# A change to a kernel

A Trainium2 kernel in Tile. Each change is traced through the code before it is run; then its result is given, and at the end why.

## The inputs

From the reference program:

~~~python
D_MODEL = 1024
BATCH = 1
SEQ = 512
DEPTH = 1
GRID_W = 64
CTX_LEN = 256
N_Q_HEADS = 8
N_KV_HEADS = 2
HEAD_DIM = 64
GROUP = N_Q_HEADS // N_KV_HEADS
ATTN_DIM = N_Q_HEADS * HEAD_DIM
KV_DIM = N_KV_HEADS * HEAD_DIM
CONV_DIM = D_MODEL - ATTN_DIM
MIX_DIM = ATTN_DIM + CONV_DIM
CONV_K = 3
OFF_K = ATTN_DIM
OFF_V = OFF_K + KV_DIM
OFF_B = OFF_V + KV_DIM
OFF_C = OFF_B + CONV_DIM
OFF_U = OFF_C + CONV_DIM
MIX_IN_DIM = OFF_U + CONV_DIM
D_FF = 2816
N_MOD = 9
ROPE_THETA = 10000.0
Q_BLOCK = 128
ATTN_SCALE = HEAD_DIM ** -0.5
EPS = 1e-6
CHUNK = 64
N_META = 16
DN_HEADS = 8
DN_DK = 128
DN_DV = 256
DN_CONV = 4
DN_QK = DN_HEADS * DN_DK
DN_V = DN_HEADS * DN_DV
SB_HEADS = 8
SB_DH = 128
SB_W = SB_HEADS * SB_DH
SB_BLOCK = 128
D_FF_2 = -(-8 * D_MODEL // (3 * 256)) * 256
PROJ_WIDTH = 2 * DN_QK + 2 * DN_V + 2 * DN_HEADS + 3 * SB_W + 2 * D_MODEL
RMS_EPS = 1e-6
L2_EPS = 1e-6
_drawn_inputs = setup_inputs
def setup_inputs(seed=0):
    out = dict(first_inputs(seed))
    for name, value in second_inputs(seed + 1).items():
        if name != "x":
            out[name + "_2"] = value
    return out
def setup_inputs(seed=0):
    import zlib
    import numpy as np
    out = dict(_drawn_inputs(seed))
    spreads = {}
    factors = {'norm_ffn1': 5.793,
     'q_norm': 8.0,
     'k_norm': 8.0,
     'attn_out_norm': 4.316,
     'conv_out_norm': 4.358,
     'norm_ffn2': 6.478,
     'norm_mix_gain_2': 4.062,
     'dn_out_norm_gain_2': 8.0,
     'sb_q_norm_gain_2': 27.492,
     'sb_k_norm_gain_2': 26.957,
     'norm_ffn_gain_2': 12.953}
    for name, (base, spread) in spreads.items():
        noise = np.random.default_rng([zlib.crc32(name.encode()), seed]).standard_normal(out[name].shape)
        drawn = base * np.exp(spread * noise) if base else spread * noise
        out[name] = __import__('jax').numpy.asarray(drawn.astype(out[name].dtype))
    for name, factor in factors.items():
        out[name] = (out[name] * factor).astype(out[name].dtype)
    return out
~~~

## The kernel

This version passes the check below. Parts that the changes do not touch are left out, as marked.

~~~python
from contextlib import ExitStack
import numpy as np
import concourse.bass as bass
import concourse.tile as tile
from concourse import mybir
F32 = mybir.dt.float32
F32R = mybir.dt.float32r
I32 = mybir.dt.int32
AF = mybir.ActivationFunctionType
ALU = mybir.AluOpType
AX = mybir.AxisListType
PSUM = bass.MemoryType.PSUM
P = 128
D = 1024
KD = 8
S = 512
C = 256
NM = 16
T = S + NM
# ... lines 20 to 38 left out
def consts():
# ... lines 40 to 54 left out
    pair = (i % 64) // 2
    cos = np.cos(ang)[:, pair].T.astype(np.float32)
    sin = np.sin(ang)[:, pair].T.astype(np.float32)
# ... lines 58 to 65 left out
def prepare(inp):
# ... lines 67 to 83 left out
    d = {
        "xt": np.ascontiguousarray(a["x"][0].T.reshape(KD, P, S)),
        "ctxt": np.ascontiguousarray(a["ctx"][0].T.reshape(KD, P, C)),
# ... lines 87 to 89 left out
        "wada": np.ascontiguousarray(a["w_ada"][0]),
# ... lines 91 to 95 left out
        "wbd": np.ascontiguousarray(a["w_branch_dn_2"][0].reshape(16, P, D)),
# ... lines 97 to 100 left out
INS = ["xt", "ctxt", "metat", "vec", "cst", "rope", "eye", "wada", "w1i", "w1o", "wmi", "wmo", "w2i", "w2o",
       "win", "wab", "wbd", "wbs", "wo", "w3i", "w3o"]
class K:
    def __init__(self, tc, d, dbg=None):
# ... lines 105 to 108 left out
        self.V, self.A, self.T = tc.nc.vector, tc.nc.scalar, tc.nc.tensor
# ... lines 110 to 121 left out
    def tt(self, out, a, b, op):
        return self.V.tensor_tensor(out=out, in0=a, in1=b, op=op)
    def stt(self, out, a, s, b, op0, op1):
        return self.V.scalar_tensor_tensor(out=out, in0=a, scalar=s, in1=b, op0=op0, op1=op1)
    def ts(self, out, a, s1, op0, s2=None, op1=None):
        if op1 is None:
            return self.V.tensor_scalar(out=out, in0=a, scalar1=s1, scalar2=None, op0=op0)
        return self.V.tensor_scalar(out=out, in0=a, scalar1=s1, scalar2=s2, op0=op0, op1=op1)
    def act(self, out, a, func, bias=0.0, scale=1.0, **kw):
        return self.A.activation(out=out, in_=a, func=func, bias=bias, scale=scale, **kw)
    def split(self, h, l, src):
        self.act(h, src, AF.Copy)
        self.tt(l, src, h.bitcast(F32), ALU.subtract)
    def wload(self, ap, n, pre=None):
        raw = self.perm.tile([P, 1024], F32, name="raw", tag="raw", bufs=3)
        if pre is not None:
            pre(raw)
        else:
            dst = raw[:, :n]
            if len(ap.shape) == 3 and ap.shape[1] * ap.shape[2] == n:
                dst = dst.rearrange("p (a b) -> p a b", b=ap.shape[2])
            self.nc.sync.dma_start(dst, ap)
        wh = self.perm.tile([P, 1024], F32R, name="wh", tag="wh", bufs=self.NW)
        wl = self.perm.tile([P, 1024], F32R, name="wl", tag="wl", bufs=self.NW)
        self.split(wh[:, :n], wl[:, :n], raw[:, :n])
        return wh, wl
    def run(self, jobs, bg=None, ahead=1):
        loaded = {}
        def load(i):
            if i < len(jobs) and i not in loaded:
                loaded[i] = [self.wload(*l) for l in jobs[i][0]]
        for i in range(len(jobs)):
            for j in range(i, i + ahead + 1):
                load(j)
            jobs[i][1](loaded.pop(i))
            if bg:
                bg(i)
    def mm3(self, out, w, y, start, stop):
        outs = out if isinstance(out, list) else [out]
        ys = y if isinstance(y, list) else [y]
        for i, (a, b) in enumerate(((0, 0), (0, 1), (1, 0))):
            for o, yy in zip(outs, ys):
                self.T.matmul(o, lhsT=w[a], rhs=yy[b], start=start and i == 0, stop=stop and i == 2)
    def gemm(self, outs, ws, nk, ys, k0=0, start=True, stop=True):
        for k in range(nk):
            wh, wl = ws[k // 8]
            c = (k % 8) * P
            self.mm3(outs, (wh[:, c:c + P], wl[:, c:c + P]), ys(k0 + k), start and k == 0, stop and k == nk - 1)
    def open_mm(self, bufs=2):
        self.es_mm.close()
        self.mmb = bufs
        self.pmm = self.es_mm.enter_context(self.tc.tile_pool(name="pmm", bufs=1, space=PSUM))
    def mmtile(self):
        return self.pmm.tile([P, 1024], F32, name="mm", tag="mm", bufs=self.mmb)
    def rsqrt(self, out, v, a):
        self.act(a, v, AF.Ln)
        self.act(out, a, AF.Exp, scale=-0.5)
        self.act(a, out, AF.Square)
        self.stt(v, v, -0.5, a, ALU.mult, ALU.mult)
        self.stt(out, v, 1.5, out, ALU.add, ALU.mult)
    def rsqrt_small(self, out, v, a, b):
        self.ts(a.bitcast(I32), v.bitcast(I32), 1, ALU.logical_shift_right)
        self.ts(out.bitcast(I32), a.bitcast(I32), -1.0, ALU.mult, float(0x5F3759DF), ALU.add)
        for _ in range(3):
            self.tt(a, out, out, ALU.mult)
            self.stt(b, v, -0.5, a, ALU.mult, ALU.mult)
            self.stt(out, b, 1.5, out, ALU.add, ALU.mult)
    def pin(self, after):
        with self.tc.issue_after(after.ins):
            return self.A.preload_act_table_set(NEXP)
    def sq_add(self, f, src, lo, hi, pool, scale=1.0):
        if f == 0:
            self.act(self.acc[:, lo:hi], src, AF.Square, scale=scale)
        else:
            q = pool.tile([P, hi - lo], F32, name="sq", tag=f"sq{hi - lo}", bufs=2)
            self.act(q, src, AF.Square, scale=scale)
            self.tt(self.acc[:, lo:hi], self.acc[:, lo:hi], q, ALU.add)
    def r_from_acc(self, r, spans, pool, bank, n=D):
        v = pool.tile([P, 770], F32, name="rv", tag="tg", bufs=1 if pool.name == "m1" else 2)
        a = pool.tile([P, 770], F32, name="ra", tag="tu", bufs=2)
        for i, (ca, cr, k) in enumerate(spans):
            ps = bank()
            self.T.matmul(ps[:, :k], lhsT=self.cs("ones"), rhs=self.acc[:, ca:ca + k], start=True, stop=True)
            self.ts(v[:, cr:cr + k], ps[:, :k], 1.0 / n, ALU.mult, EPS, ALU.add)
            o = slice(cr, cr + k)
            self.rsqrt(r[:, o], v[:, o], a[:, o])
    def make_y(self, k, src, gain, dh, dl):
        self.act(dh, src, AF.Copy, scale=gain)
        self.stt(dl, src, gain, dh.bitcast(F32), ALU.mult, ALU.subtract)
    def ffn(self, kind, w_in, w_out, groups, pool, fin, bg=None, early=None):
        A_, n = kind == "A", (768 if kind == "A" else 512)
        r = self.r
        hid = {}
        gu = {}
        def ys(k):
            y, z = self.yh[k], self.yl[k]
            if kind == "A":
                return [(y[:, :512], z[:, :512]), (self.ych[k], self.ycl[k])]
            if kind == "B":
                return [(y[:, :256], z[:, :256]), (y[:, 256:514], z[:, 256:514])]
# ... lines 222 to 231 stand in the diff
                self.V.tensor_copy(t[:, 512:514], ps[:, 768:770])
            else:
                self.tt(t[:, :512], ps[:, :512], r[:, :512], ALU.mult)
            return t
        parts = [(0, 0, 512, 512)] + ([(514, 512, 256, 513)] if A_ else [])
        def gate(f):
            def go(ws, ps=None):
# ... lines 239 to 245 stand in the diff
            return go
        def up(f, slot):
            def go(ws, ps=None):
# ... lines 249 to 255 stand in the diff
                for c, o, w, b in parts:
                    if kind == "C":
                        self.tt(t[:, c:c + w], t[:, c:c + w], g[:, c:c + w], ALU.mult)
                    else:
                        self.stt(t[:, c:c + w], t[:, c:c + w], t[:, b:b + 1], g[:, c:c + w], ALU.add, ALU.mult)
                    self.split(hh[:, o:o + w], hl[:, o:o + w], t[:, c:c + w])
                hid[f] = (hh, hl)
            return go
        def out(grp, f, last):
            def go(ws):
                ps = self.mmtile()
                pieces = lambda k: [(hid[grp[k]][0][:, o:o + w], hid[grp[k]][1][:, o:o + w]) for _, o, w, _ in parts]
                self.gemm([ps[:, o:o + w] for _, o, w, _ in parts], ws, len(grp), pieces)
                fin(f, ps, last)
            return go
        jobs = []
        for gi, grp in enumerate(groups):
            for i, f in enumerate(grp):
                jobs.append(([(w_in[f], 1024)], gate(f)))
                jobs.append(([(w_in[NF + f], 1024)], up(f, i)))
            for f in range(KD):
                jobs.append(([(w_out[f, :, grp[0]:grp[-1] + 1, :], len(grp) * P)], out(grp, f, gi == len(groups) - 1)))
        if early:
            early(jobs[0][1], jobs[1][1])
            jobs = jobs[2:]
        self.run(jobs, bg)
    def ada_dma(self, raw, m, k):
        return self.nc.sync.dma_start(raw, self.d["wada"][k * P:(k + 1) * P, m * D:(m + 1) * D])
    def ada_out(self, m, dst, src):
        self.tt(dst, src, self.vec("b_ada", m * 8, 8), ALU.add)
    def ada_pe(self, m, pool, psum, halves):
        ps = [psum.tile([P, 512], F32, name="ap", tag="b0", bufs=2) for _ in range(2)]
        for k in range(KD):
            if k % 5 < 3:
                raw = self.perm.tile([P, 1024], F32, name="raw", tag="raw", bufs=3)
            else:
                raw = pool.tile([P, 1024], F32, name="araw", tag="araw", bufs=2)
            self.last_load = self.ada_dma(raw, m, k)
            for h, (wh, wl) in enumerate(halves(k)):
                self.split(wh, wl, raw[:, h * 512:(h + 1) * 512])
                for i, w in enumerate((wh, wl)):
                    self.T.matmul(ps[h][:4], lhsT=self.csr4[:, k, :], rhs=w, start=k == 0 and i == 0, stop=k == KD - 1 and i == 1)
            yield
        row = pool.tile([P, 1024], F32, name="row", tag="araw", bufs=2)
        self.act(row[:4, :512], ps[0][:4], AF.Copy)
        self.V.tensor_copy(row[:4, 512:], ps[1][:4])
        tp = psum.tile([P, 512], F32, name="sb", tag="b1", bufs=2)
        t = tp[:, :32].rearrange("p (f c) -> p f c", c=4)
        for f in range(KD):
            self.T.transpose(t[:, f, :], row[:4, f * P:(f + 1) * P], self.cs("ident")[:4, :4])
        for i, dst in enumerate((self.mx, self.mc)):
            self.ada_out(m, dst[:, m, :], t[:, :, i])
            self.tt(dst[:, m, :], dst[:, m, :], t[:, :, 2 + i], ALU.add)
    def ada_dve(self, m, pool, psum):
        n = 2 if m < 5 else 1
        acc = [pool.tile([P, 1024], F32, name="aacc", tag=f"aacc{i}", bufs=1) for i in range(n)]
        for k in range(KD):
            raw = pool.tile([P, 1024], F32, name="araw", tag="araw", bufs=2)
            self.ada_dma(raw, m, k)
            for i in range(n):
                c = self.csil[:, k, i:i + 1]
                if k == 0:
                    self.ts(acc[i], raw, c, ALU.mult)
                else:
                    self.stt(acc[i], raw, c, acc[i], ALU.mult, ALU.add)
            yield
        for i in range(n):
            dst = (self.mx, self.mc)[i]
            t = pool.tile([P, 1024], F32, name="atr", tag="araw", bufs=2)
            self.V.transpose(t, acc[i])
            rd = pool.tile([P, 32], F32, name="ard", tag="ard", bufs=2)
            self.V.tensor_reduce(out=rd, in_=t.rearrange("p (b j) -> p b j", j=32), axis=AX.X, op=ALU.add)
            ps = psum.tile([P, 512], F32, name="aps", tag="b0", bufs=2)
            self.T.matmul(ps[:, :32], lhsT=self.sel, rhs=rd, start=True, stop=True)
            for q in range(4):
                sl = slice(32 * q, 32 * q + 32)
                self.tt(dst[sl, m, :], ps[sl, :32].rearrange("p (t q) -> p t q", q=4)[:, :, q],
                        self.vec("b_ada", m * 8, 8)[sl], ALU.add)
            yield
    def ffn1(self):
        tc, nc = self.tc, self.nc
        with ExitStack() as es:
            pool = es.enter_context(tc.tile_pool(name="f1", bufs=1, side="left", reuse_waits="tile"))
            psum = es.enter_context(tc.tile_pool(name="pf1", bufs=1, space=PSUM))
            self.ctx = [pool.tile([P, C], F32, name="ctx", tag=f"ctx{k}") for k in range(KD)]
            cs = pool.tile([P, 16], F32, name="cs")
            nc.sync.dma_start(self.vect, self.d["vec"])
            nc.sync.dma_start(self.cst[:, :P], self.d["cst"][:, :P])
            self.csil = pool.tile([P, 8, 2], F32, name="csil")
            cc = self.vec("c", 0, 16)
            self.pre = self.pin(self.act(cs, cc, AF.Silu))
            self.V.tensor_copy(self.csil, cs.rearrange("p (c k) -> p k c", c=2))
            self.csr4 = pool.tile([P, 8, 4], F32R, name="csr4")
            self.split(self.csr4[:, :, :2], self.csr4[:, :, 2:], self.csil)
            def slots(k):
                wh = self.perm.tile([P, 1024], F32R, name="wh", tag="wh", bufs=self.NW)
                wl = self.perm.tile([P, 1024], F32R, name="wl", tag="wl", bufs=self.NW)
                return [(wh[:, h * 512:(h + 1) * 512], wl[:, h * 512:(h + 1) * 512]) for h in range(2)]
            def spare(k):
                i = 4 + 2 * (k % 2)
                return [tuple(pool.tile([P, 768], F32R, name=q, tag=f"{q}{i + h}")[:, :512] for q in ("hh", "hl")) for h in range(2)]
            def after_last(ap):
                last = self.last_load
                def dma(raw):
                    with tc.issue_after(last.ins):
                        nc.sync.dma_start(raw, ap)
                return dma
            nc.vector.memset(self.r[:, 512:514], 1.0)
            for _ in self.ada_pe(1, pool, psum, slots):
                pass
            w = [None, None]
            w[0] = self.wload(None, 1024, after_last(self.d["w1i"][0]))
            with tc.issue_after(self.last_load.ins):
                for k in range(KD):
                    nc.sync.dma_start(self.x[k], self.d["xt"][k])
                    nc.sync.dma_start(self.ctx[k], self.d["ctxt"][k])
            w[1] = self.wload(None, 1024, after_last(self.d["w1i"][NF]))
            ga = pool.tile([P, 2, 8], F32, name="ga")
            self.stt(ga[:, 0], self.mx[:, 1, :], 1.0, self.vec("norm_ffn1", 0, 8), ALU.add, ALU.mult)
            self.stt(ga[:, 1], self.mc[:, 1, :], 1.0, self.vec("norm_ffn1", 0, 8), ALU.add, ALU.mult)
            for k in range(KD):
                self.make_y(k, self.x[k], ga[:, 0, k:k + 1], self.yh[k][:, :512], self.yl[k][:, :512])
                self.make_y(k, self.ctx[k], ga[:, 1, k:k + 1], self.ych[k][:, 2:], self.ycl[k][:, 2:])
            nc.sync.dma_start(self.cst[:, P:], self.d["cst"][:, P:NPERM])
            def early(gate, up):
# ... lines 381 to 386 stand in the diff
                for k in range(KD):
                    self.mm3(outs[1], (w[1][0][:, k * P:(k + 1) * P], w[1][1][:, k * P:(k + 1) * P]), ys(k), k == 0, k == KD - 1)
                    next(gen)
                    q = self.acc if k == 0 else pool.tile([P, 770], F32, name="sq", tag="tg" if k % 2 else "tu", bufs=2)
                    self.act(q[:, :512], self.x[k], AF.Square)
# ... lines 392 to 411 stand in the diff
                nc.sync.dma_start(self.sel, self.d["cst"][:, NPERM + P:])
            g2 = pool.tile([P, 2, 8], F32, name="g2")
            g4 = pool.tile([P, 2, 8], F32, name="g4")
            def rest():
                for m in range(2, 9):
                    yield from self.ada_dve(m, pool, psum)
                    if m == 2:
                        self.ts(g2[:, 0], self.mx[:, 2, :], 0.5, ALU.mult)
                        self.ts(g2[:, 1], self.mc[:, 2, :], 0.5, ALU.mult)
                    if m == 4:
                        for i, mm in enumerate((self.mx, self.mc)):
# ... lines 423 to 429 stand in the diff
                self.stt(self.ctx[f], ps[:, 512:768], g2[:, 1, f:f + 1], self.ctx[f], ALU.mult, ALU.add)
                if last:
                    self.dump("x1", f, self.x[f])
                    self.dump("c1", f, self.ctx[f])
                    self.make_y(f, self.x[f], g4[:, 0, f:f + 1], self.yh[f][:, :512], self.yl[f][:, :512])
                    self.make_y(f, self.ctx[f], g4[:, 1, f:f + 1], self.ych[f][:, 2:], self.ycl[f][:, 2:])
                    for i, m in ((0, self.mx), (1, self.mc)):
                        self.split(self.ych[f][:, i:i + 1], self.ycl[f][:, i:i + 1], m[:, 3, f:f + 1])
                        self.V.tensor_copy(self.yh[f][:, 512:514], self.ych[f][:, 0:2].bitcast(F32))
                        self.V.tensor_copy(self.yl[f][:, 512:514], self.ycl[f][:, 0:2].bitcast(F32))
                    self.sq_add(f, self.x[f], 0, 512, pool)
                    self.sq_add(f, self.ctx[f], 512, 768, pool)
            self.ffn("A", self.d["w1i"], self.d["w1o"], [list(range(0, 8)), list(range(8, 15)), list(range(15, 22))],
                     pool, fin, bg, early)
            for _ in gen:
                pass
    def mixer1(self, yc):
        tc, nc = self.tc, self.nc
        r = self.r
        W = self.d["wmi"]
        with ExitStack() as es:
            pool = es.enter_context(tc.tile_pool(name="m1", bufs=1, side="left", reuse_waits="tile"))
            es_p = es.enter_context(ExitStack())
            psum = es_p.enter_context(tc.tile_pool(name="pm1", bufs=1, space=PSUM))
            tg = "s"
            rope = pool.tile([P, 2 * S], F32, name="rope")
            nc.sync.dma_start(rope, self.d["rope"])
            cos, sin = rope[:, :S], rope[:, S:]
            blk = pool.tile([P, P], F32, name="blk")
            nc.sync.dma_start(blk, self.d["cst"][:, NPERM:NPERM + P])
            bank = lambda: psum.tile([P, 512], F32, name=tg, tag=tg, bufs=2)
            self.r_from_acc(r, [(0, 0, 512), (512, 514, 256)], pool, bank)
            nc.vector.memset(r[:, 512:514], 1.0)
            ksh = [pool.tile([P, S + C], F32R, name="ksh", tag=f"ksh{g}") for g in range(2)]
            ksl = [pool.tile([P, S + C], F32R, name="ksl", tag=f"ksl{g}") for g in range(2)]
            qs = [pool.tile([P, S], F32R, name="qs", tag=f"qs{h}") for h in range(8)]
            vs = pool.tile([P, 6, 2, P], F32R, name="vs")
            at = [pool.tile([P, S], F32, name="at", tag=f"at{j}") for j in range(4)]
            tv = pool.tile([P, 770], F32, name="tv")
            sct = [cos, sin, tv[:, :S], pool.tile([P, S], F32, name="sct")]
            v2 = lambda q: q.rearrange("p (a b) -> p a b", a=2)
            def ysA(k):
                return [(self.yh[k][:, :512], self.yl[k][:, :512]), (self.ych[k], self.ycl[k])]
            def ysB(k):
                y, z = self.yh[k], self.yl[k]
                return [(y[:, :256], z[:, :256]), (y[:, 256:514], z[:, 256:514])]
            def kv_in(ws):
                ps = self.mmtile()
                self.gemm([ps[:, :512], ps[:, 512:770]], ws, KD, ysA)
                t = pool.tile([P, 770], F32, name="tg", tag="tg", bufs=1)
                self.tt(t, ps[:, :770], r, ALU.mult)
                o = pool.tile([P, 768], F32, name="ko", tag="to", bufs=2)
                self.act(o[:, :512], t[:, :512], AF.Identity, bias=t[:, 512:513])
                self.act(o[:, 512:], t[:, 514:], AF.Identity, bias=t[:, 513:514])
                return o
            def x_in(ws, out):
                ps = self.mmtile()
                self.gemm([ps[:, :256], ps[:, 512:770]], ws, KD, ysB)
                t = pool.tile([P, 770], F32, name="tg", tag="tg", bufs=1)
                self.V.tensor_copy(t[:, 512:513], ps[:, 768:769])
                self.tt(v2(t[:, :512]), v2(ps)[:, :, :256], v2(r[:, :512]), ALU.mult)
                self.act(out, t[:, :512], AF.Identity, bias=t[:, 512:513])
            def head_norm(o, n, gain):
                q = pool.tile([P, 770], F32, name="tu", tag="tu", bufs=2)
                self.act(q[:, :n], o, AF.Square)
                v = tv
                for c in range(0, n, 512):
                    w = min(512, n - c)
                    ps = bank()
                    self.T.matmul(ps[:, :w], lhsT=blk, rhs=q[:, c:c + w], start=True, stop=True)
                    self.ts(v[:, c:c + w], ps[:, :w], 1.0 / 64, ALU.mult, EPS, ALU.add)
                a = pool.tile([P, 770], F32, name="tu", tag="tu", bufs=2)
                self.rsqrt(q[:, :n], v[:, :n], a[:, :n])
                self.stt(o, o, gain, q[:, :n], ALU.mult, ALU.mult)
            def apply_rope(o):
                q = pool.tile([P, 770], F32, name="tu", tag="tu", bufs=2)[:, :512]
                self.V.stream_shuffle(q, o, [i ^ 1 for i in range(32)])
                self.tt(q, q, sin, ALU.mult)
                self.tt(o, o, cos, ALU.mult)
                self.tt(o, o, q, ALU.add)
            def job_k(ws):
# ... lines 511 to 513 left out
                for g in range(2):
                    a, b = slice(64 * g, 64 * g + 64), slice(64 - 64 * g, 128 - 64 * g)
                    for dst in (a, b):
                        self.act(ksh[g][dst], o[a], AF.Copy)
                    for dst in (a, b):
                        self.tt(ksl[g][dst], o[a], ksh[g][a].bitcast(F32), ALU.subtract)
            def job_v(ws):
                o = kv_in(ws)
                for c0, n in ((0, 4), (4, 2)):
                    ps = psum.tile([P, 512], F32, name="pt", tag="t", bufs=2)
                    for c in range(n):
                        self.T.transpose(ps[:, c * P:(c + 1) * P], o[:, (c0 + c) * P:(c0 + c + 1) * P], self.cs("ident"))
                    src = ps[:, :n * P].rearrange("p (c g d) -> p c g d", c=n, g=2)
                    for g in range(2):
                        self.split(vs[:, c0:c0 + n, g, 0:64], vs[:, c0:c0 + n, g, 64:128], src[:, :, g, :])
            def job_q(j):
                def go(ws):
# ... lines 531 to 534 left out
                    for e in range(2):
                        a, b = slice(64 * e, 64 * e + 64), slice(64 - 64 * e, 128 - 64 * e)
                        t = qs[2 * j + e]
                        self.act(t[a], o[a], AF.Copy)
# ... lines 539 to 546 left out
            psum = es_p.enter_context(tc.tile_pool(name="pm2", bufs=1, space=PSUM))
            tg, ns2 = "t", 1
            p2 = es.enter_context(tc.tile_pool(name="m2", bufs=1, side="right", reuse_waits="tile"))
            def unit(h, half):
                g, e, j = h // 4, h % 2, h // 2
                pr = []
                for qt in range(2):
                    q0 = (half * 2 + qt) * P
                    lq = qs[h][:, q0:q0 + P]
                    sx = psum.tile([P, 1024], F32, name="sx", tag="s2", bufs=ns2)
# ... lines 557 to 560 left out
                    self.V.tensor_reduce(out=st[:, 0:1], in_=sx[:, :768], axis=AX.X, op=ALU.max)
# ... lines 562 to 564 left out
                    self.V.reciprocal(st[:, 6:7], st[:, 3:4])
                    self.act(pt, pt, AF.Copy, scale=st[:, 6:7])
# ... lines 567 to 569 left out
                for c in range(3):
                    ps = psum.tile([P, 512], F32, name="pt", tag="t", bufs=2)
# ... lines 572 to 577 left out
                    self.split(h_, l_, ps)
                    pp.append((h_, l_))
                yield
                ps = psum.tile([P, 512], F32, name="pt", tag="t", bufs=2)
# ... lines 582 to 586 left out
                self.act(tmp[:64], ps[64:, :256], AF.Copy)
# ... lines 588 to 608 left out
            def job_in(nm, j):
                def go(ws):
                    t = p2.tile([P, 514], F32, name=nm, tag=nm, bufs=1) if nm != "cc" else pool.tile([P, 768], F32, name=nm, tag="to", bufs=2)
                    if nm == "cu":
# ... lines 613 to 622 left out
                    elif nm == "cc":
# ... lines 624 to 636 left out
            def normed(src, gain, dst):
                rr = pool.tile([P, 770], F32, name="to", tag="to", bufs=2)
                self.r_from_acc(rr, [(0, 0, 512)], pool, bank, n=512)
                for j in range(4):
                    t = pool.tile([P, 770], F32, name="tu", tag="tu", bufs=2)[:, :512]
                    self.stt(t, src[j], self.vec(gain, j), rr[:, :512], ALU.mult, ALU.mult)
                    self.split(*dst[j], t)
# ... lines 644 to 646 left out
            def job_out(ops, f, last):
                def go(ws):
# ... lines 649 to 651 left out
                    if last:
                        t = pool.tile([P, 770], F32, name="tu", tag="tu", bufs=2)[:, :512]
                        self.tt(t, ps[:, :512], ra[:, :512], ALU.mult)
                    self.stt(self.x[f], t, self.mx[:, 5, f:f + 1], self.x[f], ALU.mult, ALU.add)
                    if last:
                        self.dump("x2", f, self.x[f])
                        self.make_y(f, self.x[f], g7[:, f:f + 1], self.yh[f][:, :512], self.yl[f][:, :512])
                        for i in range(2):
                            self.split(self.yh[f][:, 512 + i:513 + i], self.yl[f][:, 512 + i:513 + i], self.mx[:, 6, f:f + 1])
# ... lines 661 to 665 left out
            ra = pool.tile([P, 770], F32, name="to", tag="to", bufs=2)
            def finish(ws):
                for _ in gen:
                    pass
                self.r_from_acc(ra, [(512, 0, 512)], pool, bank, n=512)
# ... lines 671 to 674 left out
            self.r_from_acc(self.r, [(0, 0, 512)], pool, bank)
    def ffn2(self):
        tc, nc = self.tc, self.nc
        with ExitStack() as es:
# ... lines 679 to 695 left out
            self.act(ms, meta, AF.Square)
            self.sm = self.perm.tile([P, NM], F32, name="sm")
            self.V.tensor_reduce(out=self.sm, in_=ms.rearrange("p k t -> p t k"), axis=AX.X, op=ALU.add)
    def mixer2(self, upto):
        tc, nc, d = self.tc, self.nc, self.d
        es = ExitStack()
        with es:
# ... lines 703 to 714 left out
            p1 = es_1.enter_context(tc.tile_pool(name="p1", bufs=1, side="right", reuse_waits="tile"))
# ... lines 716 to 728 left out
            self.T.matmul(ps[:, :512], lhsT=self.cs("ones"), rhs=self.acc[:, :512], start=True, stop=True)
            self.T.matmul(ps[:, 512:], lhsT=self.cs("ones"), rhs=self.acc[:, 512:], start=True, stop=True)
            self.ts(v[:, NM:], ps[:, :512], 1.0 / D, ALU.mult, EPS, ALU.add)
            ps2 = q1.tile([P, 512], F32, name="z", tag="z", bufs=2)
            self.T.matmul(ps2[:, :NM], lhsT=self.cs("ones"), rhs=self.sm, start=True, stop=True)
            self.ts(v[:, :NM], ps2[:, :NM], 1.0 / D, ALU.mult, EPS, ALU.add)
# ... lines 735 to 737 left out
            self.act(a2[:, NM:], r1[:, NM:], AF.Square)
            self.tt(a2[:, NM:], ps[:, 512:], a2[:, NM:], ALU.mult)
            self.ts(a2[:, NM:], a2[:, NM:], 1.0 / D, ALU.mult, EPS, ALU.add)
# ... lines 741 to 743 left out
            self.V.tensor_copy(R[:, :NM], r1[:, :NM])
# ... lines 745 to 762 left out
            def pre_ab(raw):
                nc.vector.memset(raw, 0.0)
                nc.sync.dma_start(raw.rearrange("p (k c) -> p k c", c=P)[:, :, :16], d["wab"])
            def job_ab(ws):
# ... lines 767 to 774 left out
                self.V.tensor_copy(ab[:, :4], ps[:, :64].rearrange("p (c x) -> p c x", c=4))
                self.V.tensor_copy(ab[:16, 4], ps[:16, 64:80])
# ... lines 777 to 810 left out
            self.V.tensor_copy(col[:, :, :4], ps[:, :10].rearrange("p (a c) -> p a c", a=2)[:, :, :4])
            self.V.tensor_copy(col[:16, :, 4:], ps[:16, :10].rearrange("p (a c) -> p a c", a=2)[:, :, 4:])
# ... lines 813 to 815 left out
            def job_k(h):
                def go(ws):
                    ps = mT()
                    self.gemm([ps[:, :264], ps[:, 512:776]], ws, KD, ysT)
                    src = v2(ps)[:, :, :264]
                    hh = p1.tile([P, T], F32R, name="kh", tag="kh", bufs=2)
                    hl = p1.tile([P, T], F32R, name="kl", tag="kl", bufs=2)
                    self.split(v2(hh), v2(hl), src)
                    q = pu()
                    self.act(v2(q), src, AF.Square)
# ... lines 826 to 829 left out
                    w5 = lambda nm: p1.tile([P, 5], F32, name=nm, tag=nm, bufs=2)
                    nk, rk = w5("nk"), w5("rk")
                    self.V.tensor_copy(nk[:, 4:], col[:, 1, 4:])
# ... lines 833 to 835 left out
                    heads[h].update(k=(hh, hl), rk=rk)
                return go
            def job_q(h):
                def go(ws):
# ... lines 840 to 842 left out
                    self.act(t, ps[:, :512], AF.Copy)
                    self.act(q, t, AF.Square)
# ... lines 845 to 850 left out
                    hh = p1.tile([P, S], F32R, name="qh", tag="qh", bufs=2)
                    hl = p1.tile([P, S], F32R, name="ql", tag="ql", bufs=2)
                    self.split(hh, hl, t)
                    heads[h]["q"] = (hh, hl)
                return go
            def job_sv(h):
                def go(ws):
# ... lines 858 to 860 left out
                    self.act(v2(t), v2(ps)[:, :, :264], AF.Copy)
# ... lines 862 to 866 left out
                    self.split(vh[:, :4], vl[:, :4], ps.rearrange("p (c x) -> p c x", c=4))
                    ps = q1.tile([P, 512], F32, name="z", tag="z", bufs=2)
                    self.T.transpose(ps[:16, :P], t[:, 512:], self.cs("ident"))
                    self.split(vh[:16, 4], vl[:16, 4], ps[:16, :P])
# ... lines 871 to 873 left out
            def scr(nm, m, c0):
                i = turn[nm] = 1 - turn.get(nm, 1)
                return self.x[2 * ("sa", "ls", "lk", "xs").index(nm) + i][:m, c0:]
            def sb_head(h):
# ... lines 878 to 884 left out
                def first(j):
                    m, c0 = min(P, T - P * j), max(0, P * j - NM)
                    z = q1.tile([P, 512], F32, name="z", tag="z", bufs=2)[:m, c0:]
                    self.mm3(z, (kh[:, P * j:P * j + m], kl[:, P * j:P * j + m]), (qh[:, c0:], ql[:, c0:]), True, True)
                    xs, sa, ls, lk = scr("xs", m, c0), scr("sa", m, c0), scr("ls", m, c0), scr("lk", m, c0)
                    self.act(xs, z, AF.Copy, scale=rk[:m, j:j + 1])
# ... lines 891 to 898 left out
                    self.split(lkh, lkl, lk)
                    return m, c0, ls, lkh, lkl
                def second(j, m, c0, ls, lkh, lkl):
# ... lines 902 to 909 left out
                    wh = p1.tile([P, 512], F32R, name="wh", tag="wh", bufs=2)[:m, c0:]
                    wl = p1.tile([P, 512], F32R, name="wl", tag="wl", bufs=2)[:m, c0:]
                    rc = col[:m, 0, j:j + 1]
                    self.act(wh, ls, AF.Copy, scale=rc)
                    self.stt(wl, ls, rc, wh.bitcast(F32), ALU.mult, ALU.subtract)
                    for i, (a, b) in enumerate(((vh, wh), (vh, wl), (vl, wh))):
# ... lines 916 to 924 left out
                self.split(osb[h][0], osb[h][1], pv)
# ... lines 926 to 963 left out
            def job_gd(f):
                def go(ws):
# ... lines 966 to 971 left out
                    self.act(bd[f], t, AF.Copy)
# ... lines 973 to 985 left out
            for f in range(KD):
                self.split(mgh[f], mgl[f], ms[f])
# ... lines 988 to 997 left out
    def delta(self, es, eg, gl, kdl, beta, g5, bd, first, free, tail, last):
# ... lines 999 to 1006 left out
        def bank(tag="d"):
            return qd.tile([P, 512], F32, name=tag, tag=tag, bufs=2)
        def tile_(tag, n, bufs=1, dt=F32):
# ... lines 1010 to 1016 left out
        def conv(ws, wname, j, nj, out, c0):
# ... lines 1018 to 1023 left out
            self.act(u, t[:, c0:c0 + n], AF.Copy, scale=w(0))
# ... lines 1025 to 1052 left out
        def prep(h):
# ... lines 1054 to 1061 left out
            ps = bank()
            self.T.matmul(ps, lhsT=cs("ti"), rhs=G, start=True, stop=True)
            self.act(G, ps, AF.Exp)
            ps = bank()
# ... lines 1066 to 1070 left out
            self.act(u, kt, AF.Square)
            u2 = tile_("cu", T, 2)
            self.act(u2[:, :S], qt, AF.Square)
            ps = bank()
# ... lines 1075 to 1095 left out
            ps = bank()
# ... lines 1097 to 1102 left out
            ps = bank()
# ... lines 1104 to 1109 left out
            LD, X, tmp = self.acc, tile_("X", 256), tile_("xt", 256)
# ... lines 1111 to 1114 left out
            ps = bank()
            for c in range(4):
                self.T.matmul(ps[:, c * P:(c + 1) * P], lhsT=ch(kt, c), rhs=ch(qt, c, 0), start=True, stop=True)
            ps2 = bank()
# ... lines 1119 to 1123 left out
            ps, psm = bank(), bank()
# ... lines 1125 to 1128 left out
            for c in range(4):
                self.act(kd[:, c * P:(c + 1) * P], ps[:, c * P:(c + 1) * P], AF.Copy, scale=kdl[:, c, h:h + 1])
            self.act(kdm[:16], psm[:16, :P], AF.Copy, scale=kdl[:16, 4, h:h + 1])
# ... lines 1132 to 1143 left out
            self.V.tensor_copy(XQ[:68].rearrange("p (c i) -> p c i", i=32), X[:68].rearrange("p (i c) -> p c i", c=8))
# ... lines 1145 to 1155 left out
        def inverse(h):
# ... lines 1157 to 1162 left out
            ps = bank()
            for c in range(4):
                self.T.transpose(c_(ps, c), c_(XT, c), idn)
            self.act(X, ps, AF.Copy)
            self.tt(m3(M), m3(L), bc(cs("m5")), ALU.mult)
            ps = bank()
            for c in range(4):
                self.T.matmul(c_(ps, c), lhsT=c_(M, c), rhs=c_(XT, c), start=True, stop=True)
            self.act(t1, ps, AF.Copy)
            yield
            ps, ps2 = bank(), bank()
# ... lines 1174 to 1180 left out
            ps = bank()
            for c in range(4):
                self.T.matmul(c_(ps, c), lhsT=c_(M, c), rhs=c_(XT, c), start=True, stop=True)
            self.act(t1, ps, AF.Copy)
            ps = bank()
# ... lines 1186 to 1189 left out
        def values(h, half):
# ... lines 1191 to 1195 left out
            ps, psm = bank("e"), bank("e")
# ... lines 1197 to 1199 left out
            for c in range(4):
                self.act(vb[:, c * 256 + half * P:c * 256 + (half + 1) * P], ps[:, c * P:(c + 1) * P], AF.Copy, scale=co[:, c:c + 1])
            self.act(vbm[:16, half * P:(half + 1) * P], psm[:16, :P], AF.Copy, scale=co[:16, 4:5])
        def scan(h):
# ... lines 1204 to 1206 left out
            ps = bank("e")
            self.T.matmul(ps[:16, :256], lhsT=s["XTm"][:16, :16], rhs=s["vbm"][:16], start=True, stop=True)
            vn = tile_("vn", 256, 2)
            self.act(vn[:16], ps[:16, :256], AF.Copy)
            ps = bank("e")
            self.T.matmul(ps[:, :256], lhsT=s["kdm"][:16], rhs=vn[:16], start=True, stop=True)
            S0 = tile_("S", 256, 2)
            self.act(S0, ps[:, :256], AF.Copy)
# ... lines 1215 to 1217 left out
            for c in range(4):
                ps = bank("e")
# ... lines 1220 to 1224 left out
                self.act(oq, ps[:, 256:], AF.Copy, scale=co[:, 18 + c:19 + c])
                yield
                ps = bank("e")
                self.T.matmul(ps[:, :256], lhsT=ch(XT, c, 0), rhs=vi, start=True, stop=True)
                vn = tile_("vn", 256, 2)
                self.act(vn, ps[:, :256], AF.Copy)
                yield
                ps = bank("e")
# ... lines 1233 to 1240 left out
                sq = tile_("oq", 256, 2)
                self.act(sq, oc, AF.Square, accum_out=so[:, c:c + 1])
# ... lines 1243 to 1251 left out
        def gated(h):
            s = st[h]
            og = []
            for half in range(2):
                ps = bank("e")
# ... lines 1257 to 1262 left out
                self.split(gh, gl_, z)
                og.append((gh, gl_))
            s["og"] = og
        def job_b(h, part):
            def go(ws):
                (wh, wl), og = ws[0], st[h]["og"]
                for j in range(4):
                    f = 4 * part + j
                    ps = self.mmtile()
                    for i in range(2):
                        c = i * 512 + j * P
                        self.mm3([ps[:, :512]], (wh[:, c:c + P], wl[:, c:c + P]), [og[i]], i == 0, i == 1)
                    if h == 0:
                        self.act(bd[f], ps[:, :512], AF.Copy)
# ... lines 1277 to 1310 left out
    def ffn3(self):
        tc, nc = self.tc, self.nc
        with ExitStack() as es:
            pool = es.enter_context(tc.tile_pool(name="f3", bufs=1, side="left", reuse_waits="tile"))
            psum = es.enter_context(tc.tile_pool(name="pf3", bufs=1, space=PSUM))
            self.r_from_acc(self.r, [(0, 0, 512)], pool, lambda: psum.tile([P, 512], F32, name="sb"))
# ... lines 1317 to 1321 left out
    def body(self, upto=9):
        tc, nc = self.tc, self.nc
        with ExitStack() as es:
            perm = self.perm = es.enter_context(tc.tile_pool(name="perm", bufs=1, side="left", reuse_waits="tile"))
# ... lines 1326 to 1328 left out
            self.vect = perm.tile([P, NV], F32, name="vec")
            self.cst = perm.tile([P, NPERM], F32, name="cst")
            self.cstr = perm.tile([P, 2 * P], F32R, name="cstr")
            self.x = [perm.tile([P, S], F32, name=f"x{k}", tag=f"x{k}") for k in range(KD)]
            self.yh = [perm.tile([P, T], F32R, name=f"yh{k}", tag=f"yh{k}") for k in range(KD)]
            self.yl = [perm.tile([P, T], F32R, name=f"yl{k}", tag=f"yl{k}") for k in range(KD)]
            self.mx = perm.tile([P, 9, 8], F32, name="mx")
            self.mc = perm.tile([P, 5, 8], F32, name="mc")
            self.acc = perm.tile([P, 2 * S], F32, name="acc")
            self.r = perm.tile([P, 2 + S + C], F32, name="r")
            self.last_silu = None
            yc = es.enter_context(ExitStack())
            pyc = yc.enter_context(tc.tile_pool(name="yc", bufs=1, side="right", reuse_waits="tile"))
            self.ych = [pyc.tile([P, 2 + C], F32R, name=f"ych{k}", tag=f"ych{k}") for k in range(KD)]
            self.ycl = [pyc.tile([P, 2 + C], F32R, name=f"ycl{k}", tag=f"ycl{k}") for k in range(KD)]
# ... lines 1344 to 1360 left out
def kernel(**inputs):
# ... lines 1362 to 1371 left out
    return np.ascontiguousarray(res.reshape(D, S).T).reshape(1, S, D)
~~~

## The check

Each version is built for the chip and then run in the instruction-level simulator with its race detector on. The run must end, and the outputs must be finite and agree with the reference within bounds. A version can fail by a data race, a semaphore race, a deadlock, NaN or inf, wrong values, a read of memory that it has not written, or a refusal by the build. The simulator fills memory that was never written with NaN and refuses most reads of bytes that still belong to an earlier tile. Tile gives a tile its slot at its first write; tiles of one tag take their slots in the order in which the code first writes them, while other ready work may be reordered; a deadlock over slots is found when the kernel is built.

## Change 1, to the kernel above

~~~diff
--- before.py
+++ after.py
@@ -222,10 +222,12 @@
             return [(y[:, :512], z[:, :512])]
         def outs(ps):
             return {"A": [ps[:, :512], ps[:, 512:770]], "B": [ps[:, :256], ps[:, 512:770]], "C": [ps[:, :512]]}[kind]
-        def scaled(ps, nm):
+        def scaled(ps, nm, more=False):
             t = pool.tile([P, 770], F32, name=nm, tag=nm, bufs=2)
             if kind == "A":
                 self.tt(t, ps[:, :770], r, ALU.mult)
+                if more:
+                    self.tt(t[:, 512:514], t[:, 512:514], ps[:, 770:772], ALU.add)
             elif kind == "B":
                 v = lambda q: q.rearrange("p (a b) -> p a b", a=2)
                 self.tt(v(t[:, :512]), v(ps)[:, :, :256], v(r[:, :512]), ALU.mult)
@@ -239,7 +241,7 @@
                 if ps is None:
                     ps = self.mmtile()
                     self.gemm(outs(ps), ws, KD, ys)
-                t = scaled(ps, "tg")
+                t = scaled(ps, "tg", ws is None)
                 for c, o, w, b in parts:
                     self.last_silu = self.act(t[:, c:c + w], t[:, c:c + w], AF.Silu, bias=0.0 if kind == "C" else t[:, b:b + 1])
                 gu[f] = t
@@ -249,7 +251,7 @@
                 if ps is None:
                     ps = self.mmtile()
                     self.gemm(outs(ps), ws, KD, ys)
-                t = scaled(ps, "tu")
+                t = scaled(ps, "tu", ws is None)
                 g = gu.pop(f)
                 hh = pool.tile([P, n], F32R, name="hh", tag=f"hh{slot}")
                 hl = pool.tile([P, n], F32R, name="hl", tag=f"hl{slot}")
@@ -381,6 +383,7 @@
                 ys = lambda k: [(self.yh[k][:, :512], self.yl[k][:, :512]), (self.ych[k][:, 2:], self.ycl[k][:, 2:])]
                 ps = [self.mmtile(), self.mmtile()]
                 outs = [[p[:, :512], p[:, 514:770]] for p in ps]
+                two = lambda p: p[:, 508:1024].rearrange("p (a b) -> p a b", b=258)[:, :, 4:6]
                 gen = self.ada_pe(0, pool, psum, spare)
                 for k in range(KD):
                     self.mm3(outs[0], (w[0][0][:, k * P:(k + 1) * P], w[0][1][:, k * P:(k + 1) * P]), ys(k), k == 0, k == KD - 1)
@@ -392,20 +395,24 @@
                     self.act(q[:, 512:768], self.ctx[k], AF.Square)
                     if k:
                         nc.gpsimd.tensor_tensor(out=self.acc[:, :768], in0=self.acc[:, :768], in1=q[:, :768], op=ALU.add)
-                self.r_from_acc(self.r, [(0, 0, 512), (512, 514, 256)], pool, lambda: psum.tile([P, 512], F32, name="sb", tag="b1", bufs=2))
+                    if k == KD - 2:
+                        bank = lambda: psum.tile([P, 512], F32, name="sb", tag="b1", bufs=2)
+                        self.r_from_acc(self.r, [(0, 0, 512), (512, 514, 256)], pool, bank)
                 for _ in gen:
                     pass
-                sh = [pool.tile([P, 8, 2], F32R, name=f"sh{i}") for i in range(2)]
+                sh = pool.tile([P, 8, 2, 2], F32R, name="sh")
                 for i, m in ((0, self.mx), (1, self.mc)):
-                    self.split(sh[0][:, :, i], sh[1][:, :, i], m[:, 0, :])
-                for k in range(KD):
-                    self.act(self.ych[k][:, :2], sh[0][:, k, :].bitcast(F32), AF.Copy)
-                    self.V.tensor_copy(self.ycl[k][:, :2], sh[1][:, k, :].bitcast(F32))
+                    self.split(sh[:, :, 0, i], sh[:, :, 1, i], m[:, 0, :])
                 for p, (wh, wl), post in zip(ps, w, (gate, up)):
                     for k in range(KD):
                         c = slice(k * P, (k + 1) * P)
-                        self.mm3(p[:, 512:514], (wh[:, c], wl[:, c]), (sh[0][:, k, :], sh[1][:, k, :]), k == 0, k == KD - 1)
+                        pair = [(two(p), wh[:, c], sh[:, k], k == 0, k == KD - 1), (p[:, 512:514], wl[:, c], sh[:, k, 0], False, False)]
+                        for o, a, b, start, stop in pair if k == 0 else pair[::-1]:
+                            self.T.matmul(o, lhsT=a, rhs=b, start=start, stop=stop)
                     post(None, p)
+                for k in range(KD):
+                    self.act(self.ych[k][:, :2], sh[:, k, 0].bitcast(F32), AF.Copy)
+                    self.V.tensor_copy(self.ycl[k][:, :2], sh[:, k, 1].bitcast(F32))
                 self.act(self.cstr[:, 0:P], self.cs("sl"), AF.Copy)
                 self.act(self.cstr[:, P:2 * P], self.cs("ti"), AF.Copy)
                 self.sel = pool.tile([P, P], F32, name="sel")
@@ -423,7 +430,7 @@
                             self.stt(g4[:, i], mm[:, 4, :], 1.0, self.vec("norm_mix", 0, 8), ALU.add, ALU.mult)
             gen = rest()
             def bg(i):
-                if i > 1:
+                if i > 3:
                     next(gen, None)
             def fin(f, ps, last):
                 self.stt(self.x[f], ps[:, :512], g2[:, 0, f:f + 1], self.x[f], ALU.mult, ALU.add)
~~~

### Trace

1. Hunks, in order.
 - `scaled` gains `more`. For kind A it adds `ps[:, 770:772]` into `t[:, 512:514]`.
 - `gate` and `up` pass `ws is None`.
 - `two` is a two-piece view of bank 1 of each `mm` tile.
 - `r_from_acc` moves into the k loop, under `if k == KD - 2`. It uses tags `tg`, `tu`, `b1` and writes `self.r`.
 - `sh` becomes one tile [P, 8, 2, 2].
 - The shift matmuls go from three to two per k, and the `ych`/`ycl` copies move after both `post` calls.
 - `bg` starts at i = 4 instead of i = 2, which moves every step of `rest()`, the writer of `g2` and `g4`.

2. The view. `p[:, 508:1024]` has 516 columns, so a = 2 and b = 258. Slice 4:6 gives columns 512, 513 and 508 + 258 + 4 = 770, 771. All lie in 512..1023, which is one 2 KiB bank. The second slice of each pair in `outs` is 514:770, so nothing overlaps. `sh[:, k]` is [P, 2, 2], high pair then low pair: wh·high goes to 512:514 and wh·low to 770:772. Shapes agree.

3. Does the flag order hold the sums? At k = 0, `two(p)` runs with start=True, which clears the written-bits of the bank and writes four columns. Then wl·high adds into 512:514. At k = 1..6 the pair is reversed, both without start, so both add. At k = 7, wl goes first, then `two(p)` with stop. The context sums in 514:770 lose only their bits, not their data, since the Trainium skill's PSUM page says `first_mm` clears bits, and no later matmul adds to them. The result is wh·h + wl·h in 512:514 and wh·l in 770:772: the three products of `mm3`.

4. The consumer. `self.tt(t, ps[:, :770], r, ALU.mult)` multiplies 512:514 by `r[:, 512:514]`, set to 1.0 by `nc.vector.memset(self.r[:, 512:514], 1.0)`. The added line then reads `ps[:, 770:772]`, one PSUM input beside one SBUF input, legal for VectorE. In `ffn1`, columns 770:772 are written only in `early`, and `ws is None` holds only for its `post(None, p)`; the run jobs pass a list. That closes both ways.

5. `sh` writes. `split(sh[:, :, 0, i], sh[:, :, 1, i], m[:, 0, :])` for i = 0, 1 fills all 32 elements before any matmul. `ada_pe(0)` is drained by `for _ in gen` above, so `mx[:, 0]` exists. The first gemm that reads `ych[k]` whole is in a run job, after `early` returns, and the copies come before that. Tile makes those edges.

6. The moved `r_from_acc`. At k = 0, `acc` takes the squares of x[0]. At k = 1, GpSimd adds x[1]. At k = 6 it adds x[6], and then, in the same trip, `r_from_acc` reads `acc[:, :512]` and `acc[:, 512:768]`. Is x[7] in there? The trip k = 7 computes its `q` and adds it afterwards, and no second call to `r_from_acc` follows in `early`. Tile keeps the write at k = 7 behind the read at k = 6. So `r` uses 7 of 8 row groups while dividing by D = 1024. It is too large by about sqrt(8/7), near 7 percent, and every gate and up tile of ffn1 is scaled by it. The values are finite but wrong on every schedule.

7. Slots for that move. Tag `tg` (2 slots) is written by k = 1, 3, 5, then `rv`, then k = 7; `tu` by k = 2, 4, 6, then `ra`. Each earlier tile's readers come earlier in the code, so no cycle is seen. `b1` holds two `sb` banks, and the later `tp` of `ada_pe` comes after both have been read. Banks: mm 4, b0 2, b1 2, total 8.

8. The `bg` delay. Who writes `g2`, and when? In `rest()`, m = 2 goes first. `n = 2 if m < 5` gives n = 2. `ada_dve` yields once per k, 8 times, then once per i, 2 times: 10 yields. Only the 11th `next` leaves `ada_dve` and reaches `self.ts(g2[:, 0], self.mx[:, 2, :], 0.5, ALU.mult)`.

9. Who reads `g2` first? `jobs` for group 0, `list(range(0, 8))`, holds 16 gate/up entries followed by 8 `out` entries. `jobs = jobs[2:]` removes two, so indices 0..13 are gate/up and index 14 is `out` for f = 0. `run` calls `jobs[i][1](...)` and only afterwards `bg(i)`. Under the old `i > 1`, the calls at i = 2..12 are 11 in number, so `g2` is written after job 12, before job 14. Under `i > 3`, the calls before job 14 are at i = 4..13: ten. The 11th is `bg(14)`, after job 14.

10. Does anything else fill `g2` before that? The printed lines create it with `g2 = pool.tile([P, 2, 8], F32, name="g2")` and write it only inside `rest()`. The `gen` in `early` is a local over `ada_pe(0)` and does not advance `rest()`. So at job 14, `fin` traces `self.stt(self.x[f], ps[:, :512], g2[:, 0, f:f + 1], ...)`, and also `g2[:, 1, f:f + 1]`, before any write of the tile exists. Tile derives dependencies from traced accesses, so no edge to the later write can make the read wait; the later `ts` is instead a write after the read. The tile has no slot yet, as it gets one at its first write.

11. Remaining places. `g4` is read only in `last`, the third group, long after m = 4 is done (the 31st call, i = 34). The tail of `rest()` is drained by `for _ in gen` after `self.ffn`. Dropping two calls only lengthens that tail.

12. Weighing. Two certain faults stand. The `r` of step 6 gives finite wrong numbers, visible only at the output comparison. The `g2` read of step 10 is of bytes never written, met in the first output job of ffn1, either as the scheduler places it or as the simulator reads it, well before any comparison. The build could object in another form, but the cause would be the same. The forecast is that this version fails first with a read of unwritten memory at `g2`.

Verdict before the run: it reads memory that it has not written, or goes out of bounds (chance of passing: 2 in 100).

### Result

The version read memory that it had not written, or went out of bounds.

~~~text
RuntimeError: Attempt to read data for sbuf tensor g2_314 (id: 96) accessed memory that's uninitialized
~~~

## Trying a fix

Steps 8 to 10 found it: `g2_314` is the tile `g2`, read by `fin` before `rest()` writes it. A repair needs eleven `bg` calls before job 14; `i > 2` gives them and keeps one trip of delay. The slip of step 6, `KD - 2`, is mended too.

~~~diff
--- before.py
+++ after.py
@@ -396,5 +396,5 @@
                     if k:
                         nc.gpsimd.tensor_tensor(out=self.acc[:, :768], in0=self.acc[:, :768], in1=q[:, :768], op=ALU.add)
-                    if k == KD - 2:
+                    if k == KD - 1:
                         bank = lambda: psum.tile([P, 512], F32, name="sb", tag="b1", bufs=2)
                         self.r_from_acc(self.r, [(0, 0, 512), (512, 514, 256)], pool, bank)
@@ -431,5 +431,5 @@
             gen = rest()
             def bg(i):
-                if i > 3:
+                if i > 2:
                     next(gen, None)
             def fin(f, ps, last):
~~~

The calls at i = 3 to 13 number eleven, so both halves of `g2` are written before `fin` of job 14. `r_from_acc` now follows the addition of the eighth square, and its `b1` tiles still precede the `tp` of `ada_pe`. What remains is a fault in the new shift matmuls that the early stop could have hidden, though their columns and flags hold in steps 2 to 4. A pass is likely. Chance of passing: 90 in 100.

The patched version passed the check.

The run confirms that the read of `g2` is gone and that the outputs agree within bounds; the patched version was not run on a chip. The patch cures the fault. It gives up one of the two trips of delay, and with `KD - 1` the early place of `r_from_acc`, which again follows the last addition. An extra `next` in `bg` before job 14 could keep `i > 3`. No run tested either hunk alone.

## Why change 1 failed

A read must follow its write in traced order, because the dependencies follow the traced accesses. The rule comes from the code and the message. Before the change, `i > 1` protected the read: it gave 11 calls by i = 12, one job to spare.

The second fault has a like rule: a sum that must be complete may be read only after its last addition in the code. Order between accesses adds no missing block. Before the change, `r_from_acc` stood after the loop.

A chip would also compute wrong values (not run): the code orders the read first, so the first output block `ps` would be scaled by leftover bytes before it is added to x[0] and ctx[0].

The trace in hindsight. Steps 8 to 10 decided it. The result settles that the `g2` read is what is met.

The second fault, of step 6, stood in the failing code behind the first. No run shows its effect alone, since the failing run stopped at `g2` and the patched version mends both; that `r` would be about 7 percent too large rests on the code.

To carry over. When a background generator is started later or advanced less often, count its `next` calls up to the first job that reads what it writes, and compare with the yields before that write. When a reduction is moved into a loop, check that the last block has been added.
